# A change to a kernel

A Trainium2 kernel in raw Bass. Each change is traced through the code before it is run; then its result is given, and at the end why.

## The inputs

From the reference program:

~~~python
D_MODEL = 1024
BATCH = 1
SEQ = 1024
DEPTH = 1
MEM_LEN = 256
SB_HEADS = 8
SB_HEAD_DIM = D_MODEL // 16
SB_WIDTH = SB_HEADS * SB_HEAD_DIM
SB_BLOCK = 128
RET_HEADS = 4
RET_QK_DIM = D_MODEL // 8
RET_V_DIM = 2 * RET_QK_DIM
RET_QK_WIDTH = RET_HEADS * RET_QK_DIM
RET_V_WIDTH = RET_HEADS * RET_V_DIM
RET_CHUNK = 128
ROPE_BASE = 10000.0
N_BRANCHES = 2
OFF_SB_Q = 0
OFF_SB_K = OFF_SB_Q + SB_WIDTH
OFF_SB_V = OFF_SB_K + SB_WIDTH
OFF_RET_Q = OFF_SB_V + SB_WIDTH
OFF_RET_K = OFF_RET_Q + RET_QK_WIDTH
OFF_RET_V = OFF_RET_K + RET_QK_WIDTH
OFF_RET_G = OFF_RET_V + RET_V_WIDTH
OFF_GATE = OFF_RET_G + RET_V_WIDTH
IN_WIDTH = OFF_GATE + N_BRANCHES * D_MODEL
MEM_HEADS = 4
MEM_HEAD_DIM = D_MODEL // MEM_HEADS
FFN_HIDDEN = -(-8 * D_MODEL // (3 * 256)) * 256
DN_ALPHA = (2.0 * DEPTH) ** 0.25
DN_BETA = (8.0 * DEPTH) ** -0.25
LN_EPS = 1e-5
kernel_name = "hybrid_stickbreak_retention_deepnorm"
_drawn_inputs = setup_inputs
def setup_inputs(seed: int = 0) -> dict:
    key = jax.random.key(seed)
    ks = jax.random.split(key, 24)
    nrm = lambda k, shape: jax.random.normal(k, shape, jnp.float32)
    def dense(k, fan_in, fan_out, scale=1.0):
        return nrm(k, (DEPTH, fan_in, fan_out)) * (fan_in ** -0.5) * scale
    gain = lambda k: 1.0 + 0.02 * nrm(k, (DEPTH, D_MODEL))
    bias = lambda k, n: 0.02 * nrm(k, (DEPTH, n))
    col_scale = jnp.concatenate([
        jnp.ones((OFF_SB_V,), jnp.float32),
        jnp.full((SB_WIDTH,), DN_BETA, jnp.float32),
        jnp.ones((2 * RET_QK_WIDTH,), jnp.float32),
        jnp.full((RET_V_WIDTH,), DN_BETA, jnp.float32),
        jnp.ones((RET_V_WIDTH + N_BRANCHES * D_MODEL,), jnp.float32)])
    mem_kv_scale = jnp.concatenate([jnp.ones((D_MODEL,), jnp.float32),
                                    jnp.full((D_MODEL,), DN_BETA, jnp.float32)])
    return {
        "x": nrm(ks[0], (BATCH, SEQ, D_MODEL)),
        "mem": nrm(ks[1], (BATCH, MEM_LEN, D_MODEL)),
        "w_in": dense(ks[2], D_MODEL, IN_WIDTH) * col_scale,
        "b_gate": bias(ks[3], N_BRANCHES * D_MODEL),
        "w_sb_o": dense(ks[4], SB_WIDTH, D_MODEL),
        "w_ret_o": dense(ks[5], RET_V_WIDTH, D_MODEL),
        "w_mix_o": dense(ks[6], D_MODEL, D_MODEL, DN_BETA),
        "ln1_g": gain(ks[7]),
        "ln1_b": bias(ks[8], D_MODEL),
        "w_mem_q": dense(ks[9], D_MODEL, D_MODEL),
        "w_mem_kv": dense(ks[10], D_MODEL, 2 * D_MODEL) * mem_kv_scale,
        "w_mem_o": dense(ks[11], D_MODEL, D_MODEL, DN_BETA),
        "ln2_g": gain(ks[12]),
        "ln2_b": bias(ks[13], D_MODEL),
        "w_ffn_in": dense(ks[14], D_MODEL, 2 * FFN_HIDDEN, DN_BETA),
        "w_ffn_out": dense(ks[15], FFN_HIDDEN, D_MODEL, DN_BETA),
        "ln3_g": gain(ks[16]),
        "ln3_b": bias(ks[17], D_MODEL),
    }
def setup_inputs(seed=0):
    import zlib
    import numpy as np
    out = dict(_drawn_inputs(seed))
    spreads = {}
    factors = {'b_gate': 38.346,
     'ln1_g': 7.769,
     'ln1_b': 8.092,
     'ln2_g': 7.929,
     'ln2_b': 7.542,
     'ln3_g': 8.162,
     'ln3_b': 8.212}
    for name, (base, spread) in spreads.items():
        noise = np.random.default_rng([zlib.crc32(name.encode()), seed]).standard_normal(out[name].shape)
        drawn = base * np.exp(spread * noise) if base else spread * noise
        out[name] = __import__('jax').numpy.asarray(drawn.astype(out[name].dtype))
    for name, factor in factors.items():
        out[name] = (out[name] * factor).astype(out[name].dtype)
    return out
~~~

## The kernel

This version passes the check below. Parts that the changes do not touch are left out, as marked.

~~~python
from contextlib import ExitStack
import numpy as np
import concourse.bass as bass
from concourse import mybir
ALU = mybir.AluOpType
ACT = mybir.ActivationFunctionType
F32 = mybir.dt.float32
F32R = mybir.dt.float32r
AX_X = mybir.AxisListType.X
P = 128
D = 1024
SEQ = 1024
HALF = 512
KT = D // P
MEM = 256
SB_HEADS, SB_DIM = 8, 64
SB_PAIRS = SB_HEADS // 2
SB_WIDTH = SB_HEADS * SB_DIM
RET_HEADS, RET_QK, RET_V = 4, 128, 256
RET_WIDTH = RET_HEADS * RET_V
MEM_HEADS, MEM_DIM = 4, 256
FFN = 2816
FFN_TILES = FFN // P
FFN_PARTS = (8, 7, 7)
ALPHA = 2.0 ** 0.25
EPS = 1e-5
QT = SEQ // P
MASKED = -1e30
BLK_SB_Q, BLK_SB_K, BLK_SB_V = 0, 4, 8
BLK_RET_Q, BLK_RET_K, BLK_RET_V, BLK_RET_G = 12, 16, 20, 28
BLK_GATE_SB, BLK_GATE_RET = 36, 44
CH_RET, CH_GRET, CH_SB, CH_GSB, CH_MIX, CH_MEM, CH_MO, CH_FFN = 0, 24, 40, 55, 64, 72, 96, 104
U_RET, U_GRET, U_SB, U_GSB, U_MIX, U_MEM, U_MO, U_FFN = 0, 40, 56, 60, 74, 82, 106, 114
RU, XU = 10, 6
STEPS = SB_PAIRS * QT
EARLY = 3
def f32(ap):
    return ap.bitcast(F32)
def half(hf):
    return slice(hf * HALF, (hf + 1) * HALF)
def layer_program(nc, xT, memT, stream8, stream7, params, rope, consts, ret_branch, outT):
    ctx = ExitStack()
    with ctx:
        def sem(name):
            return ctx.enter_context(nc.semaphore(name))
        def sb(stack, name, shape, dt=F32):
            return stack.enter_context(nc.sbuf_tensor(name, shape, dt))
# ... lines 48 to 50 left out
        def stick_set(stack, j):
            for to, name in ((sq_hi, "sq_hi"), (sq_lo, "sq_lo"), (sk_hi, "sk_hi"), (sk_lo, "sk_lo")):
                to.append(sb(stack, f"{name}{j}", [P, SEQ], F32R))
            for to, name in ((sv_hi, "sv_hi"), (sv_lo, "sv_lo")):
                to.append(sb(stack, f"{name}{j}", [P, QT, P], F32R))
            beta.append(sb(stack, f"beta{j}", [P, 2, SEQ]))
# ... lines 57 to 91 left out
                stick = sb(s2, "stick", [P, 2, SEQ + 1])
# ... lines 93 to 130 left out
        unit = ctx.enter_context(nc.psum_tensor("unit", [P, 2, SEQ], F32))
        aux = ctx.enter_context(nc.psum_tensor("aux", [P, 4, HALF], F32))
# ... lines 133 to 151 left out
        qk_hi, fill_hi, v_turned, sv_hi_done, sv_split, z_ready, z_masked, z_read, stick_scanned = (
            sem(n) for n in ("qk_hi", "fill_hi", "v_turned", "sv_hi_done", "sv_split", "z_ready", "z_masked", "z_read",
                             "stick_scanned"))
        acc_saved, acc_back = sem("acc_saved"), sem("acc_back")
        w_ready, wt_ready, wt_hi, wt_split, sbo_ready, sbo_stored = (
            sem(n) for n in ("w_ready", "wt_ready", "wt_hi", "wt_split", "sbo_ready", "sbo_stored"))
        sbo_hi_done, sbo_split, branch_summed = sem("sbo_hi_done"), sem("sbo_split"), sem("branch_summed")
        mem_loaded, mem_hi_done, mem_split = sem("mem_loaded"), sem("mem_hi_done"), sem("mem_split")
# ... lines 160 to 183 left out
            def stream(source, first, chunk, count, width):
                with sp.Fori(0, count // 2) as i:
                    for s in range(2):
                        sp.wait_ge(w_split, i * 2 + (chunk + s - 1))
                        sp.dma_start(w_raw[:, s, 0:width],
                                     source[bass.ds(i * 2 + (first + s), 1)].rearrange("a p w -> p (a w)")
                                     ).then_inc(w_loaded[s], 16)
# ... lines 191 to 206 left out
        def _(pool):
# ... lines 208 to 226 left out
            def normed_lo(m, qs):
                for q in qs:
                    hf, k = divmod(q, KT)
                    pool.wait_ge(m.hi, q + 1)
                    pool.tensor_tensor(x_lo[:, k, half(hf)], ln_x[:, q % 4, :], f32(x_hi[:, k, half(hf)]), ALU.subtract
                                       ).then_inc(m.done, 1)
# ... lines 233 to 241 left out
            def single_hi(c):
                pool.wait_ge(w_loaded[c % 2], (c // 2 + 1) * 16)
                pool.wait_ge(chunk_started, c)
                pool.tensor_tensor(w_hi[c % 2][:], w_raw[:, c % 2, :], one[:].to_broadcast([P, D]), ALU.mult
                                   ).then_inc(w_hi_done, 1)
            def single_lo(c):
                pool.wait_ge(w_hi_done, c + 1)
                pool.tensor_tensor(w_lo[c % 2][:], w_raw[:, c % 2, :], f32(w_hi[c % 2][:]), ALU.subtract
                                   ).then_inc(w_split, 1)
            def residual(m, first, chunk, by_drain, width, splits):
                def stands(n, j):
                    if by_drain:
                        pool.wait_ge(unit_drained[j], n // 2 + (first // 2 + 1))
                    else:
                        pool.wait_ge(m.summed, n + 1)
                    pool.wait_ge(m.squared, n + 1)
# ... lines 258 to 303 left out
            pool.wait_ge(stick_edge, 1)
            for g in range(STEPS):
                n = (g % QT + 1) * P
                for hd in range(2):
                    pool.wait_ge(stick_scanned, 2 * g + hd + 1)
                    pool.tensor_tensor(beta[g % 2][:, hd, 0:n], beta[g % 2][:, hd, 0:n],
                                       stick[:, hd, SEQ - n + 1:SEQ + 1], ALU.mult).then_inc(w_ready, 1)
                    if g in FILL_SPLITS:
                        (single_lo if hd else single_hi)(FILL_SPLITS[g])
# ... lines 313 to 332 left out
        def _(pe):
            def triple(out, l_hi, l_lo, r_hi, r_lo, start, stop):
                pe.matmul(out, l_hi, r_lo, start=start, stop=False, skip_group_check=True)
                pe.matmul(out, l_hi, r_hi, start=False, stop=False, skip_group_check=True)
                return pe.matmul(out, l_lo, r_hi, start=False, stop=stop, skip_group_check=True)
            def free_unit(first, per, i, k):
                pe.wait_ge(unit_drained[k % 2], i * (per // 2) + (first // 2 + k // 2))
                return unit[:, k % 2, :]
# ... lines 341 to 360 left out
            def halves(u):
                return [(u[:, h * HALF:(h + 1) * HALF], slice(h * HALF, (h + 1) * HALF)) for h in range(2)]
            with pe.Fori(0, RET_HEADS) as h:
                def proj(k, c, arrived=None):
                    u = free_unit(U_RET, RU, h, k)
                    project(h * 6 + c, c % 2, halves(u), x_hi, x_lo, arrived=arrived).then_inc(unit_ready, 1)
                def turn_v(k, source):
                    u = free_unit(U_RET, RU, h, k)
                    for b in range(QT):
                        t = pe.transpose(u[:, b * P:(b + 1) * P], source[:, b * P:(b + 1) * P], ident[:])
                    t.then_inc(unit_ready, 1)
# ... lines 372 to 380 left out
                def score(t):
                    hf, kb, q0, n = ret_tile(t)
                    z = aux[:, t % 2, 0:n]
                    triple(z, rk_hi[:, kb * P:(kb + 1) * P], rk_lo[:, kb * P:(kb + 1) * P],
                           rq_hi[:, q0:q0 + n], rq_lo[:, q0:q0 + n], True, True).then_inc(rz_ready, 1)
# ... lines 386 to 421 left out
                u = free_unit(U_GRET, 2, n, 1)
                project(n * 2 + (CH_GRET + 1), 1, halves(u), ret_hi, ret_lo, arrived=ret_split).then_inc(unit_ready, 1)
            for k in range(3):
                u = free_unit(U_SB, 0, 0, k)
                project(CH_SB + k, k % 2, halves(u), x_hi, x_lo).then_inc(unit_ready, 1)
            pe.wait_ge(unit_drained[0], U_SB // 2 + 2)
            u = free_unit(U_SB, 0, 0, 3)
            for b in range(QT):
                t = pe.transpose(u[:, b * P:(b + 1) * P], vT[:, b * P:(b + 1) * P], ident[:])
            t.then_inc(unit_ready, 1)
            def logits(g):
                p, qt = divmod(g, QT)
                q, n = slice(qt * P, (qt + 1) * P), (qt + 1) * P
                if g == 0:
                    for j in range(2):
                        pe.wait_ge(unit_drained[j], U_SB // 2 + 2)
                pe.wait_ge(z_read, 2 * g)
                if p and qt == 0:
                    pe.wait_ge(fill_drained, 6 * p - 2)
                a_hi, a_lo, b_hi, b_lo = sq_hi[p % 2], sq_lo[p % 2], sk_hi[p % 2], sk_lo[p % 2]
                for c0 in range(0, n, HALF):
                    c1 = min(n, c0 + HALF)
                    for l, r, start, stop in ((a_hi, b_lo, True, False), (a_hi, b_hi, False, False),
                                              (a_lo, b_hi, False, True)):
                        for hd in range(2):
                            rows = slice(hd * SB_DIM, (hd + 1) * SB_DIM)
                            x = pe.matmul(unit[:, hd, c0:c1], l[rows, q], r[rows, c0:c1], start=start, stop=stop,
                                          skip_group_check=True)
                            if stop and c1 == n:
                                x.then_inc(z_ready, 1)
            def turn_w(g, hd):
                pe.wait_ge(w_ready, 2 * g + hd + 1)
                pe.wait_ge(wt_split, 2 * g + hd)
                if hd == 0 and g % QT == 1 and g > QT:
                    pe.wait_ge(sv_split, g // QT)
                for b in range(g % QT + 1):
                    x = pe.transpose(aux[:, b // 4, b % 4 * P:(b % 4 + 1) * P], beta[g % 2][:, hd, b * P:(b + 1) * P],
                                     ident[:])
                x.then_inc(wt_ready, 1)
            def turn_next_v(p):
                pe.wait_ge(fill_drained, 6 * p)
                pe.wait_ge(wt_split, 2 * QT * p + 2)
                for b in range(QT):
                    x = pe.transpose(aux[:, b // 4, b % 4 * P:(b % 4 + 1) * P], vT[:, b * P:(b + 1) * P], ident[:])
                x.then_inc(v_turned, 1)
            def sb_values(g, hd):
                p, qt = divmod(g, QT)
                pe.wait_ge(wt_split, 2 * g + hd + 1)
                if hd == 0:
                    if g == 0:
                        pe.wait_ge(unit_drained[1], U_SB // 2 + 2)
                    elif qt == 0:
                        pe.wait_ge(sv_split, p)
                    if g and qt % 2 == 0:
                        pe.wait_ge(sbo_stored, g)
                c0 = hd * 2 * P + qt % 2 * P
                out = aux[0:SB_DIM, 2, c0:c0 + P]
                v = slice(hd * SB_DIM, (hd + 1) * SB_DIM)
                for b in range(qt + 1):
                    keys = slice(b * P, (b + 1) * P)
                    x = triple(out, sv_hi[p % 2][:, b, v], sv_lo[p % 2][:, b, v], wT_hi[:, hd, keys], wT_lo[:, hd, keys],
                               b == 0, b == qt)
                if qt % 2 and hd:
                    x.then_inc(sbo_ready, 1)
            def fill(use, ks):
                kind, c, hf = fill_use(use)
                s = c % 2
                for k in ks:
                    wk = slice(k * P, (k + 1) * P)
                    if k == 0:
                        pe.wait_ge(fill_drained, use)
                        if hf == 0:
                            pe.wait_ge(w_split, c + 1)
                    x = pe.matmul(aux[:, 3, :], w_hi[s][:, wk], x_lo[:, k, half(hf)], start=(k == 0), stop=False,
                                  skip_group_check=True)
                    if k == 0 and hf == 0:
                        x.then_inc(chunk_started, 1)
                    pe.matmul(aux[:, 3, :], w_hi[s][:, wk], x_hi[:, k, half(hf)], start=False, stop=False,
                              skip_group_check=True)
                    x = pe.matmul(aux[:, 3, :], w_lo[s][:, wk], x_hi[:, k, half(hf)], start=False, stop=(k == KT - 1),
                                  skip_group_check=True)
                    if k == KT - 1:
                        x.then_inc(fill_ready, 1)
            for g in range(STEPS + 1):
                p, qt = divmod(g, QT)
                if g:
                    turn_w(g - 1, 0)
                if g < STEPS:
                    logits(g)
                    fill(*fill_slot(g, 0))
                if g:
                    turn_w(g - 1, 1)
                    if p and qt == 1:
                        turn_next_v(p)
                        fill(*fill_slot(g, 1))
                        sb_values(g - 1, 0)
                    else:
                        sb_values(g - 1, 0)
                        if g < STEPS:
                            fill(*fill_slot(g, 1))
                    sb_values(g - 1, 1)
                else:
                    fill(*fill_slot(g, 1))
            pe.wait_ge(z_read, 2 * STEPS)
            for k in range(4):
                u = free_unit(U_GSB, 0, 0, k)
                project(CH_GSB + k, (CH_GSB + k) % 2, halves(u), x_hi, x_lo).then_inc(unit_ready, 1)
            for hf in range(2):
                u = free_unit(U_GSB, 0, 0, 4 + hf)
                project(CH_GSB + 4, CH_GSB % 2, [(u[:, half(hf)], half(hf))], x_hi, x_lo, begins=hf == 0
                        ).then_inc(unit_ready, 1)
            for n in range(KT):
                u = free_unit(U_GSB, 0, 0, 6 + n)
                c = CH_GSB + 5 + n // 2
                project(c, c % 2, halves(u), sbo_hi, sbo_lo, kts=4, w0=4 * (n % 2), arrived=sbo_split
                        ).then_inc(unit_ready, 1)
            def spread_rstd(m, hf, counts_chunk=False):
                pe.wait_ge(m.std, hf + 1)
                for b in range(4):
                    x = pe.transpose(aux[:, 2 + hf, b * P:(b + 1) * P],
                                     ln_mean2[:, hf * HALF + b * P:hf * HALF + (b + 1) * P], ident[:])
                    if b == 0 and counts_chunk:
                        x.then_inc(chunk_started, 1)
                x.then_inc(m.turned, 1)
                pe.wait_ge(m.inverted, hf + 1)
                for b in range(4):
                    x = pe.transpose(aux[:, 2 + hf, b * P:(b + 1) * P],
                                     inv_col[:, hf, b:b + 1].to_broadcast([P, P]), ident[:])
                x.then_inc(m.rstd, 1)
            def residual(m, chunk, first, kts, arrived, stats, next_chunk=False, before=0):
                def sums(hf, counts_chunk=False):
                    pe.wait_ge(m.total_split, hf + 1)
                    for b, (hi, lo) in enumerate(((total_hi, total_lo), (total_sq_hi, total_sq_lo))):
                        x = pe.matmul(aux[:, 2 * b + hf, :], ln_ones[:], lo[:], start=True, stop=False,
                                      skip_group_check=True)
                        if counts_chunk and b == 0:
                            x.then_inc(chunk_started, 1)
                        x = pe.matmul(aux[:, 2 * b + hf, :], ln_ones[:], hi[:], start=False, stop=True,
                                      skip_group_check=True)
                    x.then_inc(m.sums_taken, 1)
                def block(i, j):
                    u = free_unit(first, 2, i, j)
                    project(i * 2 + (chunk + j), j, halves(u), a_hi, a_lo, kts=kts, arrived=arrived, before=before
                            ).then_inc(unit_ready, 1)
                with pe.Fori(0, 3 if stats else 4) as i:
                    for j in range(2):
                        block(i, j)
                if not stats:
                    return
                block(3, 0)
                halves_u = halves(free_unit(first, 2, 3, 1))
                project(chunk + 7, 1, halves_u[0:1], a_hi, a_lo, kts=kts).then_inc(m.first_half, 1)
                project(chunk + 7, 1, halves_u[1:2], a_hi, a_lo, kts=kts, begins=False).then_inc(unit_ready, 1)
                sums(0, counts_chunk=next_chunk)
                spread_rstd(m, 0)
                sums(1)
            residual(n1, CH_MIX, U_MIX, KT, n1.a_split, True, next_chunk=True)
            def mem_chunk(h, c, u, j, begins=True):
                return project(h * 6 + (CH_MEM + c), c % 2, [(u[:, j * HALF:j * HALF + MEM], slice(0, MEM))],
                               mem_hi, mem_lo, begins=begins)
            def mem_queries(h, c, u):
                project(h * 6 + (CH_MEM + c), c % 2, halves(u), x_hi, x_lo).then_inc(unit_ready, 1)
            def as_normed(m, chunk, first, mid=None):
                slots = [(first + c) % 2 for c in range(2)]
                for c in range(2):
                    pe.wait_ge(unit_drained[slots[c]], (first + c) // 2)
                    pe.wait_ge(w_split, chunk + c + 1)
                for k in range(KT):
                    pe.wait_ge(m.done, k + 1)
                    wk = slice(k * P, (k + 1) * P)
                    for c in range(2):
                        out, start, stop = unit[:, slots[c], half(0)], k == 0, k == KT - 1
                        pe.matmul(out, w_hi[c][:, wk], x_lo[:, k, half(0)], start=start, stop=False,
                                  skip_group_check=True)
# ... lines 596 to 604 left out
            def turn_mem_v():
                for dt in range(2):
                    for mt in range(2):
                        t = pe.transpose(aux[:, mt, dt * P:(dt + 1) * P], mv_T[:, dt, mt * P:(mt + 1) * P], ident[:])
                t.then_inc(turn_ready, 1)
# ... lines 610 to 619 left out
                def turn_p(hf):
                    pe.wait_ge(prob_ready, h * 2 + (hf + 1))
                    for tt in range(4):
                        for mt in range(2):
                            x = pe.transpose(aux[:, 2 * hf + mt, tt * P:(tt + 1) * P],
                                             prob[hf][:, tt, mt * P:(mt + 1) * P], ident[:])
                    x.then_inc(turn_ready, 1)
# ... lines 627 to 686 left out
        def _(act):
# ... lines 688 to 692 left out
            with act.Fori(0, RET_HEADS) as h:
                def ready(k):
                    act.wait_ge(unit_ready, h * RU + (U_RET + k + 1))
                for w in range(2):
                    act.wait_ge(rotated, h * 2 + w)
                    act.dma_start(rope_sb[:].rearrange("p a t -> p (a t)"),
                                  rope[bass.ds(h * 2 + w, 1)].rearrange("a p t -> p (a t)")).then_inc(rope_loaded, 16)
                    act.wait_ge(rotated, h * 2 + (w + 1))
                    act.activation((rq_hi, rk_hi)[w][:], tmp_a[:], ACT.Copy).then_inc(rot_hi, 1)
                ready(2)
                act.wait_ge(rot_split, h * 2 + 2)
                act.activation(tmp_a[:], unit[:, 0, :], ACT.Copy).then_inc(unit_drained[0], 1)
                ready(3)
                act.activation(tmp_b[:], unit[:, 1, :], ACT.Copy).then_inc(unit_drained[1], 1)
                ready(4)
                act.activation(rv_hi[:, :, 0:P], unit[:, 0, :].rearrange("p (b d) -> p b d", d=P), ACT.Copy
                               ).then_inc(rv_hi_done, 1)
                ready(5)
                act.activation(rv_hi[:, :, P:2 * P], unit[:, 1, :].rearrange("p (b d) -> p b d", d=P), ACT.Copy
                               ).then_inc(rv_hi_done, 1)
                def copy_output(hf):
                    ready(7 + hf)
                    act.wait_ge(ret_centered, h * 2 + hf)
                    act.activation(ret_out[:].rearrange("p e t -> p (e t)"), unit[:, (7 + hf) % 2, :], ACT.Copy
                                   ).then_inc(ret_copied, 1)
                def square_output(hf):
                    act.activation(tmp_b[:], unit[:, (7 + hf) % 2, :], ACT.Square
                                   ).then_inc(unit_drained[(7 + hf) % 2], 1)
                def mean_square(hf):
                    act.wait_ge(norm_ready, h * 2 + (hf + 1))
                    act.wait_ge(r_rstd_ready, h * 2 + hf)
                    act.activation(r_mean2[:], aux[:, 2, :], ACT.Square).then_inc(r_mean_sq, 1)
                def root(hf):
                    act.wait_ge(r_var, h * 2 + (hf + 1))
                    act.activation(r_mean2[:], r_rstd[:], ACT.Sqrt).then_inc(r_std, 1)
                diags = 0
                for t in range(12):
                    if t == 2:
                        ready(6)
                        act.wait_ge(ret_gated, h * 2)
                        act.activation(silu_g[:, 0, :], unit[:, 0, :], ACT.Silu).then_inc(unit_drained[0], 1)
                    hf, kb, q0, n = ret_tile(t)
                    a = P if q0 == kb * P else 0
                    if a:
                        diags += 1
                        if n > a:
                            act.wait_ge(diag_masked, h * 8 + diags)
                    if n > a:
                        act.wait_ge(rz_ready, h * 12 + (t + 1))
                        act.activation(rp_hi[:, t % 2, a:n], aux[:, t % 2, a:n], ACT.Copy).then_inc(rp_hi_done, 1)
                    if t == 4:
                        copy_output(0)
                    if t == 5:
                        square_output(0)
                mean_square(0)
                copy_output(1)
                square_output(1)
                root(0)
                ready(9)
                act.activation(silu_g[:, 1, :], unit[:, 1, :], ACT.Silu).then_inc(unit_drained[1], 1)
                mean_square(1)
                root(1)
            for k in range(KT):
                act.wait_ge(ret_gated, max(k + 1, 2 * RET_HEADS - 2))
                act.activation(ret_hi[:, k, :], acc[:, k, :], ACT.Copy).then_inc(ret_hi_done, 1)
            with act.Fori(0, KT) as n:
                act.wait_ge(unit_ready, n * 2 + (U_GRET + 1))
                act.wait_ge(unit_drained[1], n + U_GRET // 2)
                act.activation(gate_ret[:], unit[:, 0, :], ACT.Sigmoid, bias=par[:, bass.ds(n + 56, 1)]
                               ).then_inc(unit_drained[0], 1)
                act.wait_ge(unit_drained[1], n + (U_GRET // 2 + 1))
                act.dma_start(ret_branch[bass.ds(n, 1)].rearrange("a p t -> p (a t)"),
                              acc[:, bass.ds(n, 1), :].rearrange("p a t -> p (a t)")).then_inc(acc_saved, 16)
            act.wait_ge(unit_ready, U_SB + 1)
            act.activation(sq_hi[0][:], unit[:, 0, :], ACT.Copy, scale=SB_DIM ** -0.5).then_inc(qk_hi, 1)
            act.wait_ge(unit_ready, U_SB + 2)
            act.activation(sk_hi[0][:], unit[:, 1, :], ACT.Copy).then_inc(qk_hi, 1)
            act.wait_ge(unit_ready, U_SB + 3)
            act.activation(vT[:], unit[:, 0, :], ACT.Copy).then_inc(unit_drained[0], 1)
            act.wait_ge(unit_ready, U_SB + 4)
            act.activation(sv_hi[0][:].rearrange("p b d -> p (b d)"), unit[:, 1, :], ACT.Copy).then_inc(sv_hi_done, 1)
            def read_z(g, hd):
                n = (g % QT + 1) * P
                act.wait_ge(z_masked, 2 * g + hd + 1)
                act.activation(beta[g % 2][:, hd, 0:n], unit[:, hd, 0:n], ACT.Sigmoid)
                act.activation(stick[:, hd, SEQ - n:SEQ], unit[:, hd, 0:n], ACT.Sigmoid, scale=-1.0).then_inc(z_read, 1)
            def split_w(g, hd):
                n = (g % QT + 1) * P
                act.wait_ge(wt_ready, 2 * g + hd + 1)
                act.activation(wT_hi[:, hd, 0:n], aux[:, 0:2, :].rearrange("p b t -> p (b t)")[:, 0:n], ACT.Copy
                               ).then_inc(wt_hi, 1)
            def drain_fill(use):
                kind, c, hf = fill_use(use)
                act.wait_ge(fill_ready, use + 1)
                if kind == "gate":
                    n = c - CH_SB - 12
                    act.activation(gate_sb[:, n, half(hf)], aux[:, 3, :], ACT.Sigmoid, bias=par[:, 48 + n:49 + n]
                                   ).then_inc(fill_drained, 1)
                    return
                if kind == "v":
                    act.activation(vT[:, half(hf)], aux[:, 3, :], ACT.Copy).then_inc(fill_drained, 1)
                elif kind == "k":
                    act.activation(sk_hi[(use // 6 + 1) % 2][:, half(hf)], aux[:, 3, :], ACT.Copy).then_inc(fill_hi, 1)
                else:
                    act.activation(sq_hi[(use // 6 + 1) % 2][:, half(hf)], aux[:, 3, :], ACT.Copy, scale=SB_DIM ** -0.5
                                   ).then_inc(fill_hi, 1)
            act.wait_ge(acc_saved, 16 * KT)
            for g in range(STEPS + 1):
                p, qt = divmod(g, QT)
                if g:
                    split_w(g - 1, 0)
                if g < STEPS:
                    read_z(g, 0)
                if g:
                    split_w(g - 1, 1)
                if p and qt == 1:
                    act.wait_ge(v_turned, p)
                    act.activation(sv_hi[p % 2][:], aux[:, 0:2, :].rearrange("p b (t d) -> p (b t) d", d=P), ACT.Copy
                                   ).then_inc(sv_hi_done, 1)
                if g < STEPS:
                    read_z(g, 1)
                    if g in FILL_ENDS:
                        drain_fill(FILL_ENDS[g])
                if g and g % 2 == 0:
                    pair, two = (g - 1) // QT, (g - 1) % QT // 2
                    act.wait_ge(sbo_ready, g // 2)
                    for hd in range(2):
                        act.activation(sb_out[hd * SB_DIM:(hd + 1) * SB_DIM, pair, two * 2 * P:(two + 1) * 2 * P],
                                       aux[0:SB_DIM, 2, hd * 2 * P:(hd + 1) * 2 * P], ACT.Copy).then_inc(sbo_stored, 1)
            act.wait_ge(sbo_stored, 8 * SB_PAIRS)
            for n in range(KT):
                act.dma_start(acc[:, n, :], ret_branch[n]).then_inc(acc_back, 16)
            for k in range(4):
                act.wait_ge(sbo_stored, 8 * SB_PAIRS)
                act.activation(sbo_hi[:, k, :], sb_out[:, k, :], ACT.Copy).then_inc(sbo_hi_done, 1)
            for j in range(4):
                n = EARLY + j
                act.wait_ge(unit_ready, U_GSB + j + 1)
                act.activation(gate_late[:, j, :], unit[:, j % 2, :], ACT.Sigmoid, bias=par[:, 48 + n:49 + n]
                               ).then_inc(unit_drained[j % 2], 1)
            for hf in range(2):
                act.wait_ge(unit_ready, U_GSB + 5 + hf)
                act.activation(gate_late[:, 4, half(hf)], unit[:, hf, half(hf)], ACT.Sigmoid, bias=par[:, 55:56]
                               ).then_inc(unit_drained[hf], 1)
            def split_a(m, before, value, ks=range(KT)):
                for k in ks:
                    act.wait_ge(before, value(k))
                    act.activation(a_hi[:, k, :], acc[:, k, :], ACT.Copy).then_inc(m.a_hi, 1)
            def root(m, hf):
                act.wait_ge(m.var, hf + 1)
                act.activation(ln_mean2[:, half(hf)], ln_rstd[:, half(hf)], ACT.Sqrt).then_inc(m.std, 1)
            def statistics(m, which, first, by_drain, between=None):
                def block(i, j):
                    if by_drain:
                        act.wait_ge(unit_drained[j], i + (first // 2 + 1))
                    else:
                        act.wait_ge(m.summed, i * 2 + (j + 1))
                    act.wait_ge(m.square_added, i * 2 + j)
                    r = acc[:, bass.ds(i * 2 + j, 1), :].rearrange("p a t -> p (a t)") if not isinstance(i, int) else \
                        acc[:, 2 * i + j, :]
                    act.activation(square[:], r, ACT.Square).then_inc(m.squared, 1)
                def last_square(hf):
                    act.wait_ge(m.square_added, 7 + hf)
                    act.activation(square[:, half(hf)], acc[:, 7, half(hf)], ACT.Square).then_inc(m.squared, 1)
                def total_hi_parts(hf):
                    act.wait_ge(m.sums_taken, hf)
                    for n, (hi, t) in enumerate(((total_hi, total), (total_sq_hi, total_sq))):
                        act.wait_ge(m.total_ready, 2 * hf + n + 1)
                        act.activation(hi[:], t[:, half(hf)], ACT.Copy).then_inc(m.total_hi, 1)
                def mean_square(hf):
                    act.wait_ge(m.sums_taken, hf + 1)
                    act.activation(ln_mean2[:, half(hf)], aux[:, hf, :], ACT.Square).then_inc(m.mean_sq, 1)
                with act.Fori(0, KT // 2 - 1) as i:
                    for j in range(2):
                        block(i, j)
                act.activation(root_table[:, which:which + 1], one[:], ACT.Sqrt)
                block(3, 0)
                act.wait_ge(m.last_summed, 1)
                last_square(0)
                total_hi_parts(0)
                if between:
                    between[0]()
                if by_drain:
                    act.wait_ge(unit_drained[1], first // 2 + 4)
                else:
                    act.wait_ge(m.last_summed, 2)
                last_square(1)
                mean_square(0)
                total_hi_parts(1)
                root(m, 0)
                if between:
                    between[1]()
                mean_square(1)
            def layer_norm(m, which, between=None):
                for q in range(2 * KT):
                    hf, k = divmod(q, KT)
                    if between and q in between:
                        between[q]()
                    if q == 2:
                        root(m, 1)
# ... lines 893 to 909 left out
            def load_memory():
                act.wait_ge(unit_ready, U_MIX + KT)
                act.dma_start(mem_raw[:], memT.rearrange("(a p) t -> p a t", p=P)).then_inc(mem_loaded, 16)
            def split_memory():
                act.wait_ge(mem_loaded, 16)
                for k in range(0, KT, 4):
                    act.activation(mem_hi[:, k:k + 4, :], mem_raw[:, k:k + 4, :], ACT.Copy).then_inc(mem_hi_done, 4)
            statistics(n1, 0, U_MIX, False, (load_memory, split_memory))
            def mem_unit(s):
                return unit[:, s, :].rearrange("p (a t) -> p a t", a=2)[:, :, 0:MEM]
            def keys(h, k):
                act.wait_ge(unit_ready, h * XU + k)
                act.activation(mk_hi[:], mem_unit(0), ACT.Copy, scale=MEM_DIM ** -0.5).then_inc(mkq_hi, 1)
            def mem_values(h, k, s):
                act.wait_ge(unit_ready, h * XU + k)
                act.activation(mv_T[:], mem_unit(s), ACT.Copy).then_inc(unit_drained[s], 1)
            def queries_and_v(h, k):
                act.wait_ge(unit_ready, h * XU + k)
                act.activation(mq_hi[:, 0, :], unit[:, 0, :], ACT.Copy).then_inc(mkq_hi, 1)
                act.wait_ge(turn_ready, h * 3 + 4)
                act.activation(mv_hi[:], aux[:, 0:2, 0:MEM_DIM], ACT.Copy).then_inc(turn_hi, 1)
                act.wait_ge(unit_ready, h * XU + (k + 1))
                act.activation(mq_hi[:, 1, :], unit[:, 1, :], ACT.Copy).then_inc(mkq_hi, 1)
# ... lines 933 to 941 left out
                def split_p(hf):
                    act.wait_ge(turn_ready, h * 3 + (hf + 2))
                    act.activation(pT_hi[hf][:], aux[:, 2 * hf:2 * hf + 2, :], ACT.Copy).then_inc(turn_hi, 1)
                def store(hf, k):
                    act.wait_ge(unit_ready, h * XU + (base + k))
                    r = acc[:, bass.ds(h * 2, 2), hf * HALF:(hf + 1) * HALF] if more else \
                        acc[:, 2 * h:2 * h + 2, hf * HALF:(hf + 1) * HALF]
                    act.activation(r, unit[:, k % 2, :].rearrange("p (a t) -> p a t", a=2), ACT.Copy
                                   ).then_inc(unit_drained[k % 2], 1)
                def early_split(ks):
                    split_a(n2, unit_drained[1], lambda k: U_MEM // 2 + 10, ks)
# ... lines 953 to 993 left out
        def _(dve):
# ... lines 995 to 1003 left out
                def ready(k):
                    dve.wait_ge(unit_ready, h * RU + (U_RET + k + 1))
# ... lines 1006 to 1026 left out
                def add_blocks(hf):
                    dve.wait_ge(ret_copied, h * 2 + (hf + 1))
                    dve.wait_ge(rt_split, h * 2 + hf)
                    dve.tensor_tensor(rt_sum[:], ret_out[:, 0, :], ret_out[:, 1, :], ALU.add).then_inc(rt_added, 1)
                    dve.wait_ge(unit_drained[(7 + hf) % 2], h * 5 + (4 + hf))
                    dve.tensor_tensor(rt_sq[:], tmp_b[:, 0:HALF], tmp_b[:, HALF:SEQ], ALU.add).then_inc(rt_added, 1)
                def sums_hi(hf):
                    dve.wait_ge(norm_ready, h * 2 + hf)
                    for n, (hi, t) in enumerate(((rt_sum_hi, rt_sum), (rt_sq_hi, rt_sq))):
                        dve.wait_ge(rt_added, h * 4 + (2 * hf + n + 1))
                        dve.tensor_copy(hi[:], t[:]).then_inc(rt_hi, 1)
                def sums_lo(hf):
                    dve.wait_ge(rt_hi, h * 4 + (2 * hf + 1))
                    dve.tensor_tensor(rt_sum_lo[:], rt_sum[:], f32(rt_sum_hi[:]), ALU.subtract)
                    dve.wait_ge(rt_hi, h * 4 + (2 * hf + 2))
                    dve.tensor_tensor(rt_sq_lo[:], rt_sq[:], f32(rt_sq_hi[:]), ALU.subtract).then_inc(rt_split, 1)
# ... lines 1043 to 1059 left out
                tiles_hi = diags = 0
                for t in range(12):
                    hf, kb, q0, n = ret_tile(t)
                    a = P if q0 == kb * P else 0
                    if a:
                        dve.wait_ge(rp_split, h * 12 + t)
                        dve.wait_ge(rz_ready, h * 12 + (t + 1))
                        dve.tensor_tensor(diag[:], aux[:, t % 2, 0:P], causal[:], ALU.mult).then_inc(diag_masked, 1)
                        dve.wait_ge(diag_masked, h * 8 + (diags + 1))
                        dve.tensor_copy(rp_hi[:, t % 2, 0:P], diag[:]).then_inc(diag_hi, 1)
                        dve.wait_ge(diag_hi, h * 8 + (diags + 1))
                        dve.tensor_tensor(rp_lo[:, t % 2, 0:P], diag[:], f32(rp_hi[:, t % 2, 0:P]), ALU.subtract
                                          ).then_inc(diag_lo if n > a else rp_split, 1)
                        diags += 1
                    if n > a:
                        tiles_hi += 1
                        dve.wait_ge(rp_hi_done, h * 10 + tiles_hi)
                        dve.tensor_tensor(rp_lo[:, t % 2, a:n], aux[:, t % 2, a:n], f32(rp_hi[:, t % 2, a:n]),
                                          ALU.subtract).then_inc(rp_split, 1)
                    if t == 6:
                        add_blocks(0)
                    if t == 7:
                        sums_hi(0)
                    if t == 8:
                        sums_lo(0)
                center(0)
                add_blocks(1)
                sums_hi(1)
                sums_lo(1)
                scale(0)
                center(1)
                scale(1)
                dve.wait_ge(ret_normed, h * 2 + 2)
                dve.wait_ge(unit_drained[1], h * 5 + 5)
                for e in range(2):
                    r = acc[:, bass.ds(h * 2 + e, 1), :].rearrange("p a t -> p (a t)")
                    dve.tensor_tensor(r, r, silu_g[:, e, :], ALU.mult).then_inc(ret_gated, 1)
            for k in range(KT):
                dve.wait_ge(ret_hi_done, k + 1)
                dve.tensor_tensor(ret_lo[:, k, :], acc[:, k, :], f32(ret_hi[:, k, :]), ALU.subtract).then_inc(ret_split, 1)
            with dve.Fori(0, KT) as n:
                dve.wait_ge(unit_ready, n * 2 + (U_GRET + 2))
                dve.wait_ge(unit_drained[0], n + (U_GRET // 2 + 1))
                dve.tensor_tensor(acc[:, bass.ds(n, 1), :].rearrange("p a t -> p (a t)"), unit[:, 1, :], gate_ret[:],
                                  ALU.mult).then_inc(unit_drained[1], 1)
            dve.wait_ge(unit_drained[1], U_SB // 2)
            dve.memset(stick[:, :, SEQ:SEQ + 1], 1.0).then_inc(stick_edge, 1)
            dve.wait_ge(qk_hi, 1)
            dve.scalar_tensor_tensor(out=sq_lo[0][:], in0=unit[:, 0, :], scalar=SB_DIM ** -0.5, in1=f32(sq_hi[0][:]),
                                     op0=ALU.mult, op1=ALU.subtract).then_inc(unit_drained[0], 1)
            dve.wait_ge(qk_hi, 2)
            dve.tensor_tensor(sk_lo[0][:], unit[:, 1, :], f32(sk_hi[0][:]), ALU.subtract).then_inc(unit_drained[1], 1)
            dve.wait_ge(sv_hi_done, 1)
            dve.tensor_tensor(sv_lo[0][:].rearrange("p b d -> p (b d)"), unit[:, 1, :],
                              f32(sv_hi[0][:].rearrange("p b d -> p (b d)")), ALU.subtract).then_inc(unit_drained[1], 1)
            def mask_z(g):
                n = (g % QT + 1) * P
                dve.wait_ge(z_ready, 2 * g + 2)
                dve.tensor_tensor(unit[:, :, n - P:n], unit[:, :, n - P:n], neg[:, None, :].to_broadcast([P, 2, P]),
                                  ALU.add).then_inc(z_masked, 2)
            def scan(g, hd):
                n = (g % QT + 1) * P
                dve.wait_ge(z_read, 2 * g + hd + 1)
                left = stick[:, hd, SEQ - n:SEQ]
                dve.tensor_tensor_scan(left[:, ::-1], left[:, ::-1], left[:, ::-1], 1.0, ALU.mult, ALU.bypass
                                       ).then_inc(stick_scanned, 1)
            def split_w(g, hd):
                n = (g % QT + 1) * P
                dve.wait_ge(wt_hi, 2 * g + hd + 1)
                dve.tensor_tensor(wT_lo[:, hd, 0:n], aux[:, 0:2, :].rearrange("p b t -> p (b t)")[:, 0:n],
                                  f32(wT_hi[:, hd, 0:n]), ALU.subtract).then_inc(wt_split, 1)
            def drain_fill(use):
                kind, c, hf = fill_use(use)
                j = (use // 6 + 1) % 2
                if kind in ("k", "q"):
                    dve.wait_ge(fill_hi, use // 6 * 4 + use % 6 + 1)
                if kind == "k":
                    dve.tensor_tensor(sk_lo[j][:, half(hf)], aux[:, 3, :], f32(sk_hi[j][:, half(hf)]), ALU.subtract
                                      ).then_inc(fill_drained, 1)
                elif kind == "q":
                    dve.scalar_tensor_tensor(out=sq_lo[j][:, half(hf)], in0=aux[:, 3, :], scalar=SB_DIM ** -0.5,
                                             in1=f32(sq_hi[j][:, half(hf)]), op0=ALU.mult, op1=ALU.subtract
                                             ).then_inc(fill_drained, 1)
            for g in range(STEPS + 1):
                p, qt = divmod(g, QT)
                if g:
                    split_w(g - 1, 0)
                if g < STEPS:
                    mask_z(g)
                    scan(g, 0)
                if g:
                    split_w(g - 1, 1)
                if p and qt == 1:
                    dve.wait_ge(sv_hi_done, p + 1)
                    dve.tensor_tensor(sv_lo[p % 2][:], aux[:, 0:2, :].rearrange("p b (t d) -> p (b t) d", d=P),
                                      f32(sv_hi[p % 2][:]), ALU.subtract).then_inc(sv_split, 1)
                if g < STEPS:
                    scan(g, 1)
                    if g in FILL_ENDS:
                        drain_fill(FILL_ENDS[g])
            dve.wait_ge(acc_back, 16 * KT)
            for k in range(4):
                dve.wait_ge(sbo_hi_done, k + 1)
                dve.tensor_tensor(sbo_lo[:, k, :], sb_out[:, k, :], f32(sbo_hi[:, k, :]), ALU.subtract
                                  ).then_inc(sbo_split, 1)
            def add_branch(n):
                j = n % 2
                dve.wait_ge(unit_ready, U_GSB + 6 + n + 1)
                if n < EARLY:
                    dve.wait_ge(fill_drained, FILLS)
                    gate = gate_sb[:, n, :]
                else:
                    dve.wait_ge(unit_drained[0], U_GSB // 2 + 3)
                    dve.wait_ge(unit_drained[1], U_GSB // 2 + 3)
                    gate = gate_late[:, n - EARLY, :]
                dve.tensor_tensor(gate, gate, unit[:, j, :], ALU.mult).then_inc(unit_drained[j], 1)
                dve.wait_ge(unit_drained[j], U_GSB // 2 + 4 + n // 2)
                dve.tensor_tensor(acc[:, n, :], acc[:, n, :], gate, ALU.add).then_inc(branch_summed, 1)
            def split_a(m, ks):
                for k in ks:
                    dve.wait_ge(m.a_hi, k + 1)
                    dve.tensor_tensor(a_lo[:, k, :], acc[:, k, :], f32(a_hi[:, k, :]), ALU.subtract
                                      ).then_inc(m.a_split, 1)
            for n in range(KT - 1):
                add_branch(n)
            dve.wait_ge(unit_ready, U_MIX)
            split_a(n1, range(4))
            add_branch(KT - 1)
            split_a(n1, range(4, KT))
            def residual(m, first, add_x, stats):
                def last_totals(hf):
                    dve.wait_ge(m.last_summed if add_x or not hf else unit_drained[1],
                                hf + 1 if add_x or not hf else first // 2 + 4)
                    dve.wait_ge(m.total_added, 7 + hf)
                    dve.tensor_tensor(total[:, half(hf)], total[:, half(hf)], acc[:, 7, half(hf)], ALU.add
                                      ).then_inc(m.total_ready, 1)
                    dve.wait_ge(m.square_added, 7 + hf)
                    dve.wait_ge(m.squared, 8 + hf)
                    dve.tensor_tensor(total_sq[:, half(hf)], total_sq[:, half(hf)], square[:, half(hf)], ALU.add
                                      ).then_inc(m.total_ready, 1)
                def total_lo_parts(hf):
                    dve.wait_ge(m.total_hi, 2 * hf + 1)
                    dve.tensor_tensor(total_lo[:], total[:, half(hf)], f32(total_hi[:]), ALU.subtract)
                    dve.wait_ge(m.total_hi, 2 * hf + 2)
                    dve.tensor_tensor(total_sq_lo[:], total_sq[:, half(hf)], f32(total_sq_hi[:]), ALU.subtract
                                      ).then_inc(m.total_split, 1)
                def block(i, j):
                    r, xh, xl = (t[:, bass.ds(i * 2 + j, 1), :].rearrange("p a t -> p (a t)") if not isinstance(i, int)
                                 else t[:, 2 * i + j, :] for t in (acc, x_hi, x_lo))
                    dve.wait_ge(unit_ready, i * 2 + (first + j + 1))
                    if add_x:
                        dve.scalar_tensor_tensor(out=r, in0=f32(xh), scalar=ALPHA, in1=unit[:, j, :], op0=ALU.mult,
                                                 op1=ALU.add).then_inc(unit_drained[j], 1)
                        dve.wait_ge(unit_drained[j], i + (first // 2 + 1))
                        dve.scalar_tensor_tensor(out=r, in0=f32(xl), scalar=ALPHA, in1=r, op0=ALU.mult, op1=ALU.add
                                                 ).then_inc(m.summed, 1)
                    else:
                        dve.tensor_tensor(r, r, unit[:, j, :], ALU.add).then_inc(unit_drained[j], 1)
                if not stats:
                    with dve.Fori(0, 4) as i:
                        for j in range(2):
                            block(i, j)
                    return
                with dve.Fori(0, 3) as i:
                    for j in range(2):
                        block(i, j)
                block(3, 0)
                for hf in range(2):
                    r, u = acc[:, 7, half(hf)], unit[:, 1, half(hf)]
                    if hf:
                        dve.wait_ge(unit_ready, first + KT)
                    else:
                        dve.wait_ge(m.first_half, 1)
                    if add_x:
# ... lines 1234 to 1249 left out
            def variance(m, hf):
                dve.wait_ge(m.mean_sq, hf + 1)
                dve.scalar_tensor_tensor(out=ln_rstd[:, half(hf)], in0=aux[:, 2 + hf, :], scalar=EPS,
                                         in1=ln_mean2[:, half(hf)], op0=ALU.add, op1=ALU.subtract).then_inc(m.var, 1)
            def invert(m, hf):
                dve.wait_ge(m.turned, hf + 1)
                dve.reciprocal(inv_col[:, hf, :], aux[:, 2 + hf, :].rearrange("p (b t) -> p b t", t=P)[:, :, 0]
                               ).then_inc(m.inverted, 1)
            def center(m, q):
                hf, k = divmod(q, KT)
                dve.tensor_tensor(ln_t[:, q % 4, :], acc[:, k, half(hf)], aux[:, hf, :], ALU.subtract
                                  ).then_inc(m.centered, 1)
# ... lines 1262 to 1290 left out
            def memory_lo():
                for k in range(0, KT, 4):
                    dve.wait_ge(mem_hi_done, k + 4)
                    dve.tensor_tensor(mem_lo[:, k:k + 4, :], mem_raw[:, k:k + 4, :], f32(mem_hi[:, k:k + 4, :]),
                                      ALU.subtract).then_inc(mem_split, 4)
            def split_chunk(c):
                s = c % 2
                dve.wait_ge(w_loaded[s], (c // 2 + 1) * 16)
                dve.wait_ge(chunk_started, c)
                dve.tensor_copy(w_hi[s][:], w_raw[:, s, :]).then_inc(w_hi_done, 1)
                dve.wait_ge(w_hi_done, c + 1)
                dve.tensor_tensor(w_lo[s][:], w_raw[:, s, :], f32(w_hi[s][:]), ALU.subtract).then_inc(w_split, 1)
            def keys(h):
                dve.wait_ge(mkq_hi, h * 3 + 1)
                dve.scalar_tensor_tensor(out=mk_lo[:], in0=unit[:, 0, :].rearrange("p (a t) -> p a t", a=2)[:, :, 0:MEM],
                                         scalar=MEM_DIM ** -0.5, in1=f32(mk_hi[:]), op0=ALU.mult, op1=ALU.subtract
                                         ).then_inc(unit_drained[0], 1)
# ... lines 1308 to 1333 left out
                def split_p(hf):
                    dve.wait_ge(turn_hi, h * 3 + (hf + 2))
                    dve.tensor_tensor(pT_lo[hf][:], aux[:, 2 * hf:2 * hf + 2, :], f32(pT_hi[hf][:]), ALU.subtract
                                      ).then_inc(turn_split, 1)
# ... lines 1338 to 1377 left out
def ret_tile(t):
    hf, kb = (0, t) if t < 4 else (1, t - 4)
    q0 = max(hf * HALF, kb * P)
    return hf, kb, q0, (hf + 1) * HALF - q0
def fill_use(use):
    p, i = divmod(use, 6)
    return "gate" if p == SB_PAIRS - 1 else "kqv"[i // 2], CH_SB + 3 + 3 * p + i // 2, i % 2
FILL_USE = (0, 0, 1, 1, 2, 3, 4, 5)
def fill_slot(g, slot):
    p, qt = divmod(g, QT)
    per = 2 if qt < 4 else 4
    first = (4 * (qt % 2) if qt < 4 else 0) + per * slot
    return 6 * p + FILL_USE[qt], range(first, first + per)
FILL_ENDS = {8 * p + qt: 6 * p + FILL_USE[qt] for p in range(SB_PAIRS) for qt in (1, 3, 4, 5, 6, 7)}
FILL_SPLITS = {8 * p + qt: CH_SB + 4 + 3 * p + j for p in range(SB_PAIRS) for j, qt in enumerate((2, 5, 7))}
FILLS = 6 * SB_PAIRS
def blocks_of(w):
    k, n = w.shape
    return np.ascontiguousarray(w.reshape(k // P, P, n // P, P).transpose(2, 1, 0, 3))
# ... lines 1397 to 1438 left out
def kernel(x, mem, w_in, b_gate, w_sb_o, w_ret_o, w_mix_o, ln1_g, ln1_b, w_mem_q, w_mem_kv, w_mem_o, ln2_g, ln2_b,
# ... lines 1440 to 1457 left out
    args = [nc.dram_tensor(n, a.shape, mybir.dt.from_np(a.dtype), kind="ExternalInput").ap() for n, a in arrays.items()]
    args.append(nc.dram_tensor("outT", (D, SEQ), F32, kind="ExternalOutput").ap())
    args.insert(-1, nc.dram_tensor("ret_branch", (KT, P, SEQ), F32, kind="Internal").ap())
# ... lines 1461 to 1464 left out
~~~

## The check

Each version is built for the chip and then run in the instruction-level simulator with its race detector on. The run must end, and the outputs must be finite and agree with the reference within bounds. A version can fail by a data race, a semaphore race, a deadlock, NaN or inf, wrong values, a read of memory that it has not written, or a refusal by the build. The simulator fills memory that was never written with NaN and refuses most reads of bytes that still belong to an earlier tile.

## Change 1, to the kernel above

~~~diff
--- before.py
+++ after.py
@@ -504,10 +504,11 @@
                         x.then_inc(fill_ready, 1)
             for g in range(STEPS + 1):
                 p, qt = divmod(g, QT)
+                if g < STEPS:
+                    logits(g)
                 if g:
                     turn_w(g - 1, 0)
                 if g < STEPS:
-                    logits(g)
                     fill(*fill_slot(g, 0))
                 if g:
                     turn_w(g - 1, 1)
@@ -799,11 +800,10 @@
             act.wait_ge(acc_saved, 16 * KT)
             for g in range(STEPS + 1):
                 p, qt = divmod(g, QT)
-                if g:
-                    split_w(g - 1, 0)
                 if g < STEPS:
                     read_z(g, 0)
                 if g:
+                    split_w(g - 1, 0)
                     split_w(g - 1, 1)
                 if p and qt == 1:
                     act.wait_ge(v_turned, p)
@@ -1142,10 +1142,11 @@
                                              ).then_inc(fill_drained, 1)
             for g in range(STEPS + 1):
                 p, qt = divmod(g, QT)
+                if g < STEPS:
+                    mask_z(g)
                 if g:
                     split_w(g - 1, 0)
                 if g < STEPS:
-                    mask_z(g)
                     scan(g, 0)
                 if g:
                     split_w(g - 1, 1)
~~~

### Trace

1. Hunks.
- PE loop: `logits(g)` moves ahead of `turn_w(g - 1, 0)`; touches `unit` (banks of hd 0 and 1), `aux[:, 0:2]`, z_read, z_ready, fill_drained, w_ready, wt_split.
- ACT loop: `read_z(g, 0)` moves ahead of `split_w(g - 1, 0)`; touches `beta[g % 2]`, `stick[:, 0]`, `wT_hi`, z_masked, z_read, wt_ready, wt_hi.
- DVE loop: `mask_z(g)` moves ahead of `split_w(g - 1, 0)`; touches `unit`, `wT_lo`, z_ready, z_masked, wt_hi, wt_split.

2. Does the new order close a cycle? At trip g: `logits(g)` waits z_read ≥ 2g, given by ACT trip g-1. `mask_z(g)` waits z_ready ≥ 2g+2, `read_z(g, 0)` waits z_masked ≥ 2g+1. `turn_w(g-1, 0)` waits w_ready ≥ 2g-1 (Pool, after `scan(g-1, 0)`) and wt_split ≥ 2g-2 (DVE trip g-1). ACT `split_w(g-1, 0)` waits wt_ready 2g-1, DVE then waits wt_hi 2g-1. Trip 1: z_read 2, z_ready 4, z_masked 3, w_ready 1, wt_split 0, wt_ready 1, wt_hi 1. Trip 8: `fill_drained` ≥ 6·1-2 = 4 needs use 3, drained at g = 5. Trip 32 runs no logits. Every wait points to an earlier trip or earlier in the chain, so no deadlock.

3. Counts: each engine makes the same increments in the same per-semaphore order, and no semaphore gains an incrementing engine. The fill calls do not move among themselves.

4. `unit`: `logits(g)` overwrites it after z_read ≥ 2g, which follows both reads of step g-1 and, through z_masked, `mask_z(g-1)`. That wait travels with the function.

5. `beta[g % 2][:, 0]`: `read_z(g, 0)` overwrites what `turn_w(g-2, 0)` read. ACT trip g-1 holds `act.wait_ge(wt_ready, 2 * g + hd + 1)` for step g-2, reaching 2g-2, ahead of it. Pool's write of step g-2 precedes those transposes by w_ready. Closed by that wait.

6. `wT_hi[:, 0]`: `split_w(g-1, 0)` overwrites what `sb_values(g-2, 0)` read. It waits wt_ready from `turn_w(g-1, 0)`, later on PE, and the Trainium skill, PSUM — Partial Sum Buffer, says matmuls complete in program order. `aux[:, 0:2]` keeps its wt_split and sv_split waits inside `turn_w`.

7. `stick[:, 0]`: there is one `stick`, shape `[P, 2, SEQ + 1]`, not indexed by g % 2. Pool reads `stick[:, hd, SEQ - n + 1:SEQ + 1]` for step g-1 and increments w_ready. ACT writes `stick[:, hd, SEQ - n:SEQ]` in `read_z(g, 0)`. What orders the write after the read? In the old code: Pool w_ready 2g-1 → `pe.wait_ge(w_ready, 2 * g + hd + 1)` in `turn_w(g-1, 0)` → wt_ready → ACT `split_w(g-1, 0)` → `read_z(g, 0)`. A second path ran `turn_w(g-1, 0)` → `logits(g)` → `mask_z(g)` → z_masked.

8. Both paths are cut. `read_z(g, 0)` now waits only z_masked, from `mask_z(g)`, which waits z_ready from `logits(g)`, now ahead of `turn_w(g-1, 0)`. At g = 1: Pool step 0, hd 0 reads columns 897 to 1024; `read_z(1, 0)` writes columns 768 to 1023; 897 to 1023 overlap on all partitions.

9. Is there a side path from Pool's step 0 multiply? Ahead of `logits(1)` PE waits only z_read, unit_drained in `logits(0)` and, in the trip 0 fills, fill_drained ≥ 0 and w_split ≥ 44 for chunk CH_SB + 3 = 43. The splits inside Pool's loop begin at FILL_SPLITS[2] = CH_SB + 4 = 44, so chunk 43 is not split after that multiply within the loop; the lines that split it are left out. DVE before `mask_z(1)` waited z_ready, z_read only in trip 0 (FILL_ENDS has no key 0). ACT before `read_z(1, 0)` waited z_masked and acc_saved. None carries w_ready, so read and write are unordered. Middle trips repeat this: at g = 5 the latest w_ready known to PE is 8, from `turn_w(3, 1)`, while 9 is needed. At g = 31 it knows 60 and needs 61.

10. `stick[:, 1]`: `read_z(g, 1)` still follows ACT `split_w(g-1, 1)`, whose wt_ready 2g comes after w_ready 2g. That half stays ordered. `scan(g, 0)` still waits z_read 2g+1, but rewrites the same hd 0 bytes; it follows DVE `split_w(g-1, 0)`, which carries w_ready 2g-1.

11. No new operand, shape or allocation appears, so the build has nothing new to refuse. The missing edge of steps 8 and 9 stands on every schedule, first at g = 1: ACT's write to `stick[:, 0]` against Pool's read. Wrong weights are only possible, depending on timing, and would surface later. The run is expected to stop on a data race on `stick`.

Verdict before the run: it fails with a data race (chance of passing: 4 in 100).

### Result

The version failed with a data race.

~~~text
RaceCondition: Single-core race (core 0)
WRITE(stick) without proper synchronization with prior op READ(stick) which is Pool instruction #95, but this WRITE is only synchronized with Pool instructions through #94.
Prior Instruction I-266 :  PL TensorTensor wait:S[stick_scanned]>=1 out=[dt.float32@beta0_set:[[2048, 128], [1, 128]]] in=[dt.float32@beta0_set:[[2048, 128], [1, 128]], dt.float32@stick_set+897:[[2050, 128], [1, 128]]] op=AluOpType.mult  update:S[w_ready]++1
Current Instruction I-7037 : ACT Activation out=[dt.float32@stick_set+768:[[2050, 128], [1, 256]]] in=[dt.float32@unit_set:[[2048, 128], [1, 256]], 0, -1, 0] func=ActivationFunctionType.Sigmoid  update:S[z_read]++1
~~~

## Trying a fix

Steps 7 to 9 found it: Pool #95 (I-266, columns 897 to 1024 of stick) is the step 0 multiply, and I-7037 is the write in read_z(1, 0). A repair owes that write w_ready 2g-1; waiting in read_z keeps all three moves.

~~~diff
--- before.py
+++ after.py
@@ -777,4 +777,6 @@
                 act.wait_ge(z_masked, 2 * g + hd + 1)
                 act.activation(beta[g % 2][:, hd, 0:n], unit[:, hd, 0:n], ACT.Sigmoid)
+                if g and hd == 0:
+                    act.wait_ge(w_ready, 2 * g - 1)
                 act.activation(stick[:, hd, SEQ - n:SEQ], unit[:, hd, 0:n], ACT.Sigmoid, scale=-1.0).then_inc(z_read, 1)
             def split_w(g, hd):
~~~

Pool's multiply of step g-1, hd 0 brings w_ready to 2g-1, so the write now follows that read and the scan before it. Only Pool is seen to increment w_ready. That multiply needs scan(g-1, 0) and earlier chunk splits, none of which waits for read_z(g, 0), so no cycle closes. The hd 1 half keeps its wt_ready path. The remaining risk is a second race that the first one hid. Chance of passing: 91 in 100.

The patched version passed the check.

The pass confirms that ordering the hd 0 `stick` write after Pool's multiply cures the fault, with all three moves in place; the patched version was not run on a chip. The guard adds no wait for hd 1, so the run bears out the wt_ready path for that half. The write waits for the multiply, as it did before the change; the logits, mask and `beta` activation keep their early place. The try's claims that only Pool increments `w_ready` and that no earlier chunk split waits for `read_z(g, 0)` rest partly on left-out lines; the pass agrees with them.

## Why change 1 failed

The rule: a write into bytes of a buffer that another engine still reads needs a semaphore path from that read's completion. The Trainium skill, Trainium Architecture — The Big Picture, says engines synchronize only through semaphores. Before the change, Pool's increment reached ACT through the wait in `turn_w`, which preceded both paths to the write. A chip is therefore exposed too: ACT could overwrite `stick` mid-read and corrupt `beta` (not run).

The trace in hindsight. Steps 7 and 8 decided it and hold: the columns they give match the offsets in the message. Step 9 rested on left-out lines for the split of chunk 43, and said so; the message settles that doubt for the first case, since the write was ordered after Pool only through #94. The patched version adds only the hd 0 wait before the `stick` write, so the checker accepts what steps 2 to 6 closed and, in step 10, the hd 1 chain. The new wait also precedes `scan(g, 0)` through z_read, so the pass does not test alone the DVE chain that step 10 gives for that scan; it holds by the code. The pass settles nothing about the chip.

To carry over. When calls in a raw Bass loop are reordered, list each buffer that the moved call writes, a double-buffered one too, find the previous reader of the same bytes on another engine, and check that a semaphore chain from that reader's increment still precedes the write, since the chain may have run through waits inside the calls that were overtaken.
